# A change to a kernel

A Trainium2 kernel in raw Bass. Each change is traced through the code before it is run; then its result is given, and at the end why.

## The inputs

From the reference program:

~~~python
D_MODEL = 1024
BATCH = 1
SEQ = 1024
DEPTH = 1
DEC_BATCH = 8
DEC_SEQ = 4
PAST_LEN = 1024
PAGE_SIZE = 128
HEAD_DIM = 64
MIX_W = D_MODEL
ATT_W = MIX_W // 2
SB_HEADS = ATT_W // HEAD_DIM
SB_BIAS_INIT = -7.0
CONV_CH = MIX_W - ATT_W
CONV_WIDTH = 31
IN_W = 3 * ATT_W + 2 * CONV_CH
Q_BLOCK = 128
N_EXPERTS = 16
N_EXPERT_GROUPS = 4
EXPERTS_PER_GROUP = N_EXPERTS // N_EXPERT_GROUPS
TOP_K = 2
D_EXPERT = D_MODEL // 2
EPS = 1e-6
kernel_name = 'hymba_stickbreak_conformer_moe_step'
_drawn_inputs = setup_inputs
def setup_inputs(seed: int = 0) -> dict:
    key = jax.random.key(seed)
    ks = jax.random.split(key, 32)
    f32 = jnp.float32
    n_pages = PAST_LEN // PAGE_SIZE
    n_used = DEC_BATCH * n_pages
    n_pool = n_used + n_used // 4
    nrm = lambda k, shape, s: jax.random.normal(k, shape, f32) * s
    page_table = jax.random.permutation(ks[5], n_pool)[:n_used].reshape(DEC_BATCH, n_pages).astype(jnp.int32)
    return {
        'x_prompt': nrm(ks[0], (BATCH, SEQ, D_MODEL), 1.0),
        'x_sample': nrm(ks[1], (DEC_BATCH, DEC_SEQ, D_MODEL), 1.0),
        'cache_k': nrm(ks[2], (DEPTH, n_pool, PAGE_SIZE, SB_HEADS, HEAD_DIM), 1.0),
        'cache_v': nrm(ks[3], (DEPTH, n_pool, PAGE_SIZE, SB_HEADS, HEAD_DIM), 1.0),
        'state_conv': nrm(ks[4], (DEPTH, DEC_BATCH, CONV_WIDTH - 1, CONV_CH), 0.5),
        'page_table': page_table,
        'c_prompt': nrm(ks[6], (BATCH, D_MODEL), 1.0),
        'c_sample': nrm(ks[7], (DEC_BATCH, D_MODEL), 1.0),
        'w_ada': nrm(ks[8], (DEPTH, D_MODEL, 6 * D_MODEL), 0.5 * D_MODEL ** -0.5),
        'b_ada': nrm(ks[9], (DEPTH, 6 * D_MODEL), 0.02),
        'norm_mix': 1.0 + nrm(ks[10], (DEPTH, D_MODEL), 0.05),
        'norm_ffn': 1.0 + nrm(ks[11], (DEPTH, D_MODEL), 0.05),
        'w_in': nrm(ks[12], (DEPTH, D_MODEL, IN_W), D_MODEL ** -0.5),
        'q_norm': 1.0 + nrm(ks[13], (DEPTH, HEAD_DIM), 0.05),
        'k_norm': 1.0 + nrm(ks[14], (DEPTH, HEAD_DIM), 0.05),
        'sb_bias': SB_BIAS_INIT + nrm(ks[25], (DEPTH, SB_HEADS), 0.1),
        'conv_w': nrm(ks[15], (DEPTH, CONV_WIDTH, CONV_CH), CONV_WIDTH ** -0.5),
        'conv_b': nrm(ks[16], (DEPTH, CONV_CH), 0.02),
        'conv_ln_g': 1.0 + nrm(ks[17], (DEPTH, CONV_CH), 0.05),
        'conv_ln_b': nrm(ks[18], (DEPTH, CONV_CH), 0.02),
        'w_out': nrm(ks[19], (DEPTH, MIX_W, D_MODEL), MIX_W ** -0.5),
        'w_router': nrm(ks[20], (D_MODEL, N_EXPERTS), D_MODEL ** -0.5),
        'b_router': nrm(ks[21], (N_EXPERTS,), 0.01),
        'w_gate': nrm(ks[22], (DEPTH, N_EXPERTS, D_MODEL, D_EXPERT), D_MODEL ** -0.5),
        'w_up': nrm(ks[23], (DEPTH, N_EXPERTS, D_MODEL, D_EXPERT), D_MODEL ** -0.5),
        'w_down': nrm(ks[24], (DEPTH, N_EXPERTS, D_EXPERT, D_MODEL), D_EXPERT ** -0.5),
    }
def setup_inputs(seed=0):
    import zlib
    import numpy as np
    out = dict(_drawn_inputs(seed))
    spreads = {}
    factors = {'cache_k': 7.533,
     'cache_v': 5.912,
     'q_norm': 8.0,
     'sb_bias': 6.979,
     'conv_b': 5.156,
     'conv_ln_g': 4.128,
     'conv_ln_b': 8.0}
    for name, (base, spread) in spreads.items():
        noise = np.random.default_rng([zlib.crc32(name.encode()), seed]).standard_normal(out[name].shape)
        drawn = base * np.exp(spread * noise) if base else spread * noise
        out[name] = jnp.asarray(drawn.astype(out[name].dtype))
    for name, factor in factors.items():
        out[name] = (out[name] * factor).astype(out[name].dtype)
    return out
~~~

## The kernel

This version passes the check below. Parts that the changes do not touch are left out, as marked.

~~~python
from contextlib import ExitStack
import concourse.bass as bass
from concourse import mybir
F32 = mybir.dt.float32
BF16 = mybir.dt.bfloat16
I32 = mybir.dt.int32
ALU = mybir.AluOpType
ACT = mybir.ActivationFunctionType
AX_X = mybir.AxisListType.X
P = 128
EPS = 1e-6
NEG = -1.0e30
# ... lines 13 to 15 left out
    def put(self, ins):
        self.n += 1
        ins.then_inc(self.sem, 1)
    def wait(self, back=0):
        if self.n - back > 0:
            self.eng.wait_ge(self.sem, self.n - back)
# ... lines 22 to 25 left out
def decoder_step(nc, x_prompt, x_sample, cache_k, cache_v, state_conv, page_table, c_prompt, c_sample,
# ... lines 27 to 31 left out
    DB, DS = x_sample.shape[:2]
    NS = DB * DS
    NPOOL, PAGE, H, HD = cache_k.shape[1:]
    NPG = page_table.shape[1]
    PAST = NPG * PAGE
    AW = H * HD
    CW, CC = conv_w.shape[1:]
# ... lines 39 to 46 left out
    NPAIR = H // 2
# ... lines 48 to 59 left out
    assert AW == 512 and CC == 512 and D == 1024 and PAGE == P and NS == 32 and F == 512
# ... lines 61 to 63 left out
    qT_d = nc.dram_tensor("qT_d", [NPAIR, P, SEQ], F32).ap()
    kT_d = nc.dram_tensor("kT_d", [NPAIR, P, SEQ], F32).ap()
# ... lines 66 to 79 left out
    with ctx:
        def sb(name, shape, dt=F32):
            return ctx.enter_context(nc.sbuf_tensor(name, shape, dt))
        def sem(name):
            return ctx.enter_context(nc.semaphore(name))
        big = sb("big", [P, 24576])
# ... lines 86 to 90 left out
        identf = sb("identf", [P, P])
        identb = sb("identb", [P, P], BF16)
        causal = sb("causal", [P, P], BF16)
        before = sb("before", [P, P], BF16)
        onesb = sb("onesb", [P, P], BF16)
        q_of_row = sb("q_of_row", [DS, H, DS], BF16)
# ... lines 97 to 104 left out
        pt = sb("pt", [1, DB * NPG], I32)
        st = sb("st", [P, 64])
        qTs = sb("qTs", [P, NPAIR, NS])
        kTs = sb("kTs", [P, NPAIR, NS])
# ... lines 109 to 132 left out
        bank = ctx.enter_context(nc.psum_tensor("bank", [P, 8, 512], F32))
# ... lines 134 to 137 left out
        w_in_sb = big[:, 0:A0].rearrange("p (k n) -> p k n", k=KD)
        c9 = big[0:1 + DB, A0:A0 + D]
        csig = big[0:1 + DB, A0 + D:A0 + 2 * D]
# ... lines 141 to 144 left out
        hrow = big[:, A0:A0 + 2 * D].rearrange("p (s n) -> p s n", s=2)
        hT = big[:, A0 + 2 * D:A0 + 4 * D].rearrange("p (s k n) -> p s k n", s=2, k=KD)
# ... lines 147 to 156 left out
        SX = TAIL + DS
        G0 = NCH * GX
        glu_s = low[:, G0:G0 + NCH * DB * SX].rearrange("p (c b n) -> p c b n", c=NCH, b=DB)
        B0 = G0 + NCH * DB * SX
# ... lines 161 to 164 left out
        ln_a = big[:, 15368:17416].rearrange("p (c n) -> p c n", c=NCH)
        ln_b = big[:, 12288:14336].rearrange("p (c n) -> p c n", c=NCH)
        ln_d = big[:, 14336:14848]
        ln_s = [big[:, 19464:19976], big[:, 14848:15360], big[:, 19976:19976 + NS]]
        stage = big[:, 0:6144].rearrange("p (s w n) -> p s w n", s=2, w=3)
        WIDE = (SEQ, SEQ // 2)
        SG0 = (6144, 6144 + 2 * WIDE[0])
        sig = [[big[:, SG0[w] + h * WIDE[w]:SG0[w] + (h + 1) * WIDE[w]] for h in range(2)] for w in range(2)]
        KP0 = (9216, 9216 + 2 * (WIDE[0] + 1))
        keep = [[big[:, KP0[w] + h * (WIDE[w] + 1):KP0[w] + (h + 1) * (WIDE[w] + 1)] for h in range(2)]
                for w in range(2)]
        AT0 = (12296, 12296 + 2 * WIDE[0])
        aT = [[big[:, AT0[w] + h * WIDE[w]:AT0[w] + (h + 1) * WIDE[w]] for h in range(2)] for w in range(2)]
        O0 = 24576 - NPAIR * TOK
        oT = big[:, O0:].rearrange("p (c n) -> p c n", c=NPAIR)
        KS = PAST // 4
        KN = KS + DS
        S0 = 17416
# ... lines 183 to 195 stand in the diff
        v_pg = low[:, B0:B0 + NPG * AW].rearrange("p (g n) -> p g n", g=NPG)
        w_out_sb = mid[:, :].rearrange("p (k n) -> p k n", k=KD)
        h2T = big[:, 17416:19464].rearrange("p (s k n) -> p s k n", s=2, k=KD)
        sqx = mods[:, :]
        lgT = big[:, 20008:20008 + 2 * P].rearrange("p (s n) -> p s n", s=2)
        lg_strip = bank[:, 6, 2 * P:4 * P].rearrange("p (s n) -> p s n", s=2)
        assert 20008 + 2 * P <= O0 and NT * E <= 2 * P
        x1 = low[:, 0:3 * D].rearrange("p (t n) -> p t n", t=3)
        h2 = [low[:, 3 * D:4 * D], low[:, B0 + 3 * D:B0 + 4 * D]]
        mod2 = low[:, B0:B0 + 3 * D].rearrange("p (w n) -> p w n", w=3)
        gffn = h2[1]
        mod2_s = low[:, G0:G0 + 3 * AC].rearrange("p (w n) -> p w n", w=3)
        gffn_s = low[:, G0 + 3 * AC:G0 + 4 * AC]
# ... lines 209 to 241 left out
        wts = big[:, :].rearrange("p (s n) -> p s n", s=2)
        wg_sb = wts[:, :, 0:4096].rearrange("p s (k n) -> p s k n", k=KD)
        wu_sb = wts[:, :, 4096:8192].rearrange("p s (k n) -> p s k n", k=KD)
        wd_sb = wts[:, :, 8192:12288].rearrange("p s (k n) -> p s k n", k=KF)
        xg = mid[:, 0:2048].rearrange("p (s n) -> p s n", s=2)
        xgT = mid[:, 2048:4096].rearrange("p (s k n) -> p s k n", s=2, k=KD)
        act_t = xt[:, :, 0:F]
        actT = mid[:, 5120:6144].rearrange("p (s k n) -> p s k n", s=2, k=KF)
        y_t = mid[:, 6144:8192].rearrange("p (s n) -> p s n", s=2)
        gate_row = low[:, 0:2 * D].rearrange("p (s n) -> p s n", s=2)
        xb = low[:, 2 * D:4 * D].rearrange("p (s n) -> p s n", s=2)
        phase = sem("phase")
        settled = sem("settled")
        names = ("c_in const_in pool_const c_sig c_silu cT_ps cT_sb st_ps st_sb ada_used rows_done late_used "
                 "late_rows mod1_in modT_ps modT_sb qkw_in "
                 "x_sq x_var x_rstd h_ready hT_ps hT_sb mm_chunk sg_done glu_done qk_sq qk_var qk_rstd qk_scaled "
                 "qk_done v_done post_ps glu_sb q_sb k_sb qkT_st conv_st "
                 "qk_mm keep_done sig_done scan_done a_done at_ps at_sb pv_mm o_sb w_attn_in w_conv_in "
                 "kt_ps kt_act qbd_done s_mm s_keep s_sig s_left s_scan s_a s_at s_at_sb s_pv s_o_all s_o_ps s_o "
                 "h2T_sb lg_mm "
                 "tok_ready col_ready exp_ready tiles_ready "
                 "xg_ps xgT_sb xgT_hi g_mm u_mm g_sig g_act act_done aT_ps aT_sb y_mm y_done x1_st "
                 "v_in dve_c pool_c").split()
        S = {n: sem(n) for n in names}
        first = ("x_sq x_var x_rstd h_ready hT_ps hT_sb mm_chunk sg_done glu_done qk_sq qk_var qk_rstd qk_scaled "
                 "qk_done v_done post_ps glu_sb q_sb").split()
        third = ("ln_mean ln_cent ln_sq ln_var ln_dv ln_std ln_norm ln_sig ln_done mod2_in mix_mm x1_tmp x1_done "
                 "x2_sq x2_var x2_rstd h2_done h2_ps").split()
        S |= {n: S[m] for n, m in zip(third, first, strict=True)}
        routing = {"z_ready": ("s_scan", DB), "mask_ready": ("s_a", DB), "rank_ready": ("s_at", DB),
                   "eq_ready": ("s_left", DB), "part_ready": ("s_keep", 2 * DB), "hot_ready": ("s_at_sb", 2 * DB),
                   "row32_ready": ("s_o_all", DB), "slots_done": ("s_o_ps", DB)}
        merging = {"ln_sum": ("c_silu", 1), "ln_sum2": ("cT_ps", 1), "ln_diag": ("cT_sb", 1), "ln_bc": ("st_ps", 1),
                   "conv_done": ("modT_ps", 2), "row_sum": ("modT_sb", 2), "first_in": ("c_in", 32),
                   "lgT_ps": ("c_sig", 1), "lgT_sb": ("rows_done", 2)}
        S |= {n: S[m] for n, (m, _) in (routing | merging).items()}
        MM_ALL = NCHUNK * NTP + 1
        counted = {"hT_sb": 2 * NT, "mm_chunk": MM_ALL, "post_ps": 3 * NT}
        N0 = {n: counted.get(m, NT) for n, m in zip(third, first, strict=True)}
        N0 |= {n: n0 for n, (_, n0) in (routing | merging).items()}
        ada_in = [sem(f"ada_in{i}") for i in range(NEARLY)]
        late_in = [sem(f"late_in{i}") for i in range(NLBUF)]
        brow_in = [sem(f"brow_in{i}") for i in range(2)]
        rows_stored = [sem(f"rows_stored{i}") for i in range(2)]
        x_in = [sem(f"x_in{i}") for i in range(2)]
        kv_st = [sem(f"kv_st{i}") for i in range(2)]
        stage_in = [sem(f"stage_in{i}") for i in range(2)]
        k_in = ada_in
# ... lines 290 to 330 left out
        U = NPAIR * NTP
        CYCLES = U // 2
        assert NTP == 8 and NPG == 8 and DB == 8 and CYCLES == 2 * DB and KS == 2 * PAGE
# ... lines 334 to 357 left out
        def _(sp):
# ... lines 359 to 363 left out
            sp.dma_start(c9[1:1 + DB, :], c_sample).then_inc(S["c_in"], 16)
# ... lines 365 to 398 left out
            half_b = DB // 2
# ... lines 400 to 403 left out
            for j in range(4):
                const(bs[NS * j:NS * (j + 1), :], bass.AP(sb_bias.tensor, 0, [[1, H], [0, DS], [1, 1]]))
# ... lines 406 to 422 left out
            def store_tile(t):
                s = t % 2
                sp.wait_ge(S["qk_done"], t + 1)
                sp.dma_start(kp_out[t * P:(t + 1) * P, :], qk_t[:, s, AW:]).then_inc(kv_st[s], 16)
# ... lines 427 to 431 left out
                sp.dma_start(qT_d.rearrange("c p n -> p c n")[:, :, t * P:(t + 1) * P],
                             qT_t.rearrange("p (c n) -> p c n", c=NPAIR)).then_inc(S["qkT_st"], 16)
                sp.wait_ge(S["k_sb"], t + 1)
                sp.dma_start(kT_d.rearrange("c p n -> p c n")[:, :, t * P:(t + 1) * P],
                             kT_t.rearrange("p (c n) -> p c n", c=NPAIR)).then_inc(S["qkT_st"], 16)
            def store_sample():
# ... lines 438 to 442 left out
                for j in range(4):
                    sp.dma_start(bass.AP(new_conv_sample.tensor, (TAIL - DS) * CC + j * P,
                                         [[TAIL * CC, DB], [CC, DS], [1, P]]),
# ... lines 446 to 451 left out
            for t in range(NT):
# ... lines 453 to 462 left out
                if t == 2:
                    sp.dma_start(new_conv_sample[0, :, 0:TAIL - DS, :], state_conv[0, :, DS:TAIL, :])\
# ... lines 465 to 484 left out
            with sp.Fori(0, DB) as b:
                pages = []
                for g in range(NPG):
                    pages.append(sp.value_load(pt[0:1, bass.ds(b * NPG + g, 1)], min_val=0, max_val=NPOOL - 1))
                    sp.wait_ge(S["kt_ps"], 8 * b + g + 1)
                    sp.dma_start(k_pg[g], ck[bass.ds(pages[g], 1), :, :]
                                 .rearrange("a p n -> (a p) n")).then_inc(k_in[g], 16)
                sp.wait_ge(S["s_pv"], b + 1)
                for g in range(NPG):
                    sp.dma_start(v_pg[:, g, :], cv[bass.ds(pages[g], 1), :, :].rearrange("a p n -> (a p) n"))\
                        .then_inc(S["v_in"], 16)
                sp.dma_start(v_new, vs_out[bass.ds(b * DS, DS), :]).then_inc(S["v_in"], 16)
# ... lines 497 to 517 left out
            sp.wait_ge(S["s_mm"], DB)
            for k in range(KD):
                sp.dma_start(w_out_sb[:, k, :], w_out[0, k * P:(k + 1) * P, :])\
                    .then_inc(S[("w_attn_in", "w_conv_in")[k // NPAIR]], 16)
            load_x2(0)
            sp.wait_ge(S["s_pv"], DB + 1)
# ... lines 524 to 529 left out
            for w in range(3):
                base = ((2, 4, 3)[w] - 2) * NS * D
                for j in range(4):
                    sp.dma_start(mod2_s[NS * j:NS * (j + 1), w, :],
                                 bass.AP(mods_d.tensor, base + D + AC * j, [[D, DB], [0, DS], [1, AC]]))\
# ... lines 535 to 591 left out
        def _(pool):
            c = Chain(pool, S["pool_c"])
            c.put(pool.memset(identf[:, :], 0.0))
# ... lines 595 to 604 left out
            for m in (identf, identb):
                ins = pool.affine_select(out=m[:, :], in_=m[:, :], compare_op=ALU.not_equal, fill=1.0, base=0,
                                         pattern=[[-1, P]], channel_multiplier=1)
                if m is identf:
# ... lines 609 to 613 left out
            pool.affine_select(out=q_of_row[:, :, :], in_=q_of_row[:, :, :], compare_op=ALU.not_equal, fill=1.0,
                               base=0, pattern=[[0, H], [-1, DS]], channel_multiplier=1)
            for v, base, step in ((ramp_i[:, 0:NC], 0, 1), (ramp_i[:, NC:NC + EG], EG, -1),
                                  (ramp_i[:, NC + EG:NC + EG + E], E, -1),
                                  (ramp_i[:, NC + EG + E:NC + EG + E + NCAP], 0, UR),
                                  (ramp_i[:, NC + EG + E + NCAP:NC + EG + E + NCAP + NT], 1, 1),
                                  (ramp_i[:, NC + EG + E + NCAP + NT:], 1, 1)):
                pool.iota(v, pattern=[[step, v.shape[1]]], base=base, channel_multiplier=0)
            pool.wait_ge(S["pool_const"], 1)
            for j in range(4):
                c.wait()
                own = strip_sum[:, 0:NS]
                c.put(pool.tensor_copy(own, identf[:, 0:NS]) if j == 0 else
                      pool.tensor_tensor(own, own, identf[:, NS * j:NS * (j + 1)], ALU.add))
# ... lines 628 to 633 stand in the diff
            def rstd_x(t):
                pool.wait_ge(S["x_var"], t + 1)
                pool.tensor_tensor(st[:, 2 + t % 2:3 + t % 2], st[:, t % 2:t % 2 + 1], mhalf[:, 0:1], ALU.pow)\
                    .then_inc(S["x_rstd"], 1)
            rstd_x(0)
            rstd_x(1)
            for t in range(NT):
                pool.wait_ge(S["qk_var"], t + 1)
                pool.tensor_tensor(st[:, 32:48], st[:, 16:32], mhalf[:, :], ALU.pow).then_inc(S["qk_rstd"], 1)
                if t + 2 < NT:
                    rstd_x(t + 2)
                pool.wait_ge(S["qk_scaled"], t + 1)
                if t == 0:
                    pool.wait_ge(S["const_in"], 16 * N_CONST)
# ... lines 648 to 652 left out
            y_smp = cvT[:, :, SEQ:TOK].rearrange("p c (b n) -> p c b n", b=DB)
            t_smp = cv_tmp.rearrange("p (c b n) -> p c b n", c=NCH, b=DB)
            def per_channel(k):
                return cw[:, :, k:k + 1].unsqueeze(3).broadcast_to([P, NCH, DB, DS])
            c.put(pool.tensor_tensor(y_smp, glu_s[:, :, :, 0:DS], per_channel(0), ALU.mult))
            for tap in range(1, CW):
                c.put(pool.tensor_tensor(t_smp, glu_s[:, :, :, tap:tap + DS], per_channel(tap), ALU.mult))
# ... lines 660 to 750 left out
        def _(act):
# ... lines 752 to 755 left out
            nc.scalar.activation(cT[:, :, 0:1 + DB],
                                 bank[:, 0, 0:KD * 16].rearrange("p (k n) -> p k n", k=KD)[:, :, 0:1 + DB],
                                 ACT.Copy).then_inc(S["cT_sb"], 1)
# ... lines 759 to 765 left out
            def norm_x(t):
                act.wait_ge(S["x_rstd"], t + 1)
                act.wait_ge(S["x_sq"], t + 1)
                nc.scalar.activation(hrow[:, t % 2, :], xt[:, t % 2, :], ACT.Copy,
                                     scale=st[:, 2 + t % 2:3 + t % 2]).then_inc(S["h_ready"], 1)
            def evac_hT(t):
# ... lines 772 to 776 left out
                for k in range(KD):
                    jb = NS * (k // 2)
                    ins = nc.scalar.activation(hT[:, t % 2, k, :], flat[:, 2560 + k * P:2560 + (k + 1) * P],
                                               ACT.Identity, scale=modT[:, 1, k % 2, jb:jb + 1],
# ... lines 781 to 787 left out
            def evac_const():
                act.wait_ge(S["st_ps"], 1)
                nc.scalar.activation(cw[:, :, 0:CW + 3],
                                     bank[:, 1, 0:NCH * 64].rearrange("p (k n) -> p k n", k=NCH)[:, :, 0:CW + 3],
                                     ACT.Copy).then_inc(S["st_sb"], 1)
                for j in range(2):
                    for ch in range(NCH):
                        nc.scalar.activation(
                            glu_s[:, ch, 4 * j:4 * j + 4, 0:TAIL],
                            bank[:, (2, 7)[j], ch * 120:(ch + 1) * 120].rearrange("p (b n) -> p b n", b=4),
                            ACT.Copy).then_inc(S["st_sb"], 1)
                nc.scalar.activation(nbb[:, :], bb[:, :], ACT.Copy, scale=-1.0)
                nc.scalar.activation(nbs[:, :], bs[:, :], ACT.Copy, scale=-1.0)
            def evac_post(t):
                if t < NTP:
                    act.wait_ge(S["post_ps"], 3 * t + 1)
                    nc.scalar.activation(glu_x[:, :, TAIL + t * P:TAIL + (t + 1) * P],
                                         bank[:, 7, :].rearrange("p (k n) -> p k n", k=NCH), ACT.Copy)\
                        .then_inc(S["glu_sb"], 1)
                    for j, (dst, done) in enumerate(((qT_t, "q_sb"), (kT_t, "k_sb"))):
# ... lines 808 to 810 left out
                        nc.scalar.activation(dst, bank[:, 5 + j, :], ACT.Copy).then_inc(S[done], 1)
                else:
                    act.wait_ge(S["post_ps"], 3 * t + 3)
                    nc.scalar.activation(glu_s[:, :, :, TAIL:],
                                         bank[:, 7, 0:P].rearrange("p (c b n) -> p c b n", c=NCH, b=DB),
                                         ACT.Copy).then_inc(S["glu_sb"], 1)
                    for j, (dst, done) in enumerate(((qTs, "q_sb"), (kTs, "k_sb"))):
                        nc.scalar.activation(dst[:, :, :],
                                             bank[:, 5 + j, 0:P].rearrange("p (k n) -> p k n", k=NPAIR),
                                             ACT.Copy).then_inc(S[done], 1)
            evac_hT(0)
            for t in range(NTP):
# ... lines 823 to 842 left out
                nc.scalar.activation(v_t[:, s, :], bank[:, 4, :], ACT.Copy).then_inc(S["v_done"], 1)
# ... lines 844 to 852 left out
            nc.scalar.activation(v_t[:, s, 0:P], bank[:, 0, 2 * P:3 * P], ACT.Copy).then_inc(S["v_done"], 1)
# ... lines 854 to 856 left out
            act.wait_ge(S["qbd_done"], 1)
            stage_pair(act, 1)
            def sigmoids(i):
# ... lines 860 to 864 left out
                for h in range(2):
# ... lines 866 to 869 left out
                    nc.scalar.activation(keep[w][h][:, first:first + n], bank[:, 2 * (i % 2) + h, 0:n],
                                         ACT.Sigmoid, scale=-(HD ** -0.5),
                                         bias=nbb[:, 2 * pair + h:2 * pair + h + 1]).then_inc(S["keep_done"], 1)
                for h in range(2):
                    if u >= 2:
                        act.wait_ge(S["at_ps"], 2 * (i - 3) + h + 1)
                    nc.scalar.activation(sig[w][h][:, b0 * P:b1 * P], bank[:, 2 * (i % 2) + h, 0:n], ACT.Sigmoid,
                                         scale=HD ** -0.5, bias=bb[:, 2 * pair + h:2 * pair + h + 1])\
                        .then_inc(S["sig_done"], 1)
            def evac_aT(i):
# ... lines 880 to 882 left out
                for h in range(2):
                    act.wait_ge(S["at_ps"], 2 * i + h + 1)
                    nc.scalar.activation(aT[u % 2][h][:, b0 * P:b1 * P], bank[:, TURN_BANK["a", 2 * i + h], 0:(b1 - b0) * P],
                                         ACT.Copy).then_inc(S["at_sb"], 1)
            def evac_page(n):
                act.wait_ge(S["kt_ps"], 8 + n + 1)
                act.wait_ge(S["s_mm"], n // NPG)
                g = n % NPG
                nc.scalar.activation(kT[:, :, g * P:(g + 1) * P],
                                     bank[:, TURN_BANK["k", n], :].rearrange("p (c n) -> p c n", c=NPAIR),
                                     ACT.Copy).then_inc(S["kt_act"], 1)
            def sigmoids_s(b):
                act.wait_ge(S["s_mm"], b + 1)
                act.wait_ge(S["s_at"], b)
                act.wait_ge(S["s_a"], b)
                for dst, scale, bias, done in ((keep_s, -(HD ** -0.5), nbs, "s_keep"), (sig_s, HD ** -0.5, bs, "s_sig")):
                    nc.scalar.activation(dst[:, 0:KS], bank[:, 7, 0:KS], ACT.Sigmoid, scale=scale, bias=bias[:, :])\
                        .then_inc(S[done], 1)
                    nc.scalar.activation(dst[3 * NS:, KS:KS + DS], bank[3 * NS:, 7, KS:KS + DS], ACT.Sigmoid,
# ... lines 902 to 910 stand in the diff
                nc.scalar.activation(oT[:, pair, qb * P:(qb + 1) * P], bank[:, 6, 0:P], ACT.Copy).then_inc(S["o_sb"], 1)
            def ln_square(j):
                c0, n = LN_COLS[j]
                act.wait_ge(S["ln_cent"], N0["ln_cent"] + j + 1)
                if j >= 1:
                    act.wait_ge(S["ln_sum2"], N0["ln_sum2"] + j)
                nc.scalar.activation(ln_a[:, :, 0:n], cvT[:, :, c0:c0 + n], ACT.Square).then_inc(S["ln_sq"], 1)
            sigmoids(0)
            for c in range(CYCLES):
                if c in (5, 9):
                    act.wait_ge(S["pv_mm"], 2 * c - 2)
                    stage_pair(act, (c + 3) // 4)
                sigmoids(3 * c + 1)
# ... lines 924 to 946 left out
            def ln_gate(j):
# ... lines 948 to 951 left out
                for ch in range(NCH):
                    nc.scalar.activation(ln_b[:, ch, 0:n], cvT[:, ch, c0:c0 + n], ACT.Sigmoid,
                                         scale=cw[:, ch, CW + 1:CW + 2], bias=cw[:, ch, CW + 2:CW + 3])\
# ... lines 955 to 962 left out
            def strip_logits(t):
# ... lines 964 to 967 left out
                nc.scalar.activation(lgT[:, t % 2, 0:n], lg_strip[:, t % 2, 0:n], ACT.Copy).then_inc(S["lgT_sb"], 1)
            ln_gate(0)
            for t in range(NT):
# ... lines 971 to 977 left out
                if t < NTP:
                    for j in range(2):
                        nc.scalar.activation(h2T[:, t % 2, 4 * j:4 * j + 4, :],
                                             bank[:, 4 + j, :].rearrange("p (k n) -> p k n", k=4), ACT.Copy)\
                            .then_inc(S["h2T_sb"], 1)
                else:
                    nc.scalar.activation(h2T[:, t % 2, 0:2, :], bank[:, 4, 0:2 * P].rearrange("p (k n) -> p k n", k=2),
                                         ACT.Copy).then_inc(S["h2T_sb"], 2)
                for j, at in LN_AT.items():
                    if t == at:
                        ln_square(j)
                    if t == at + 1:
                        ln_gate(j)
                if t == LN_AT[2] + 1:
                    nc.scalar.activation(st[:, 60:61], mhalf[:, 0:1], ACT.Exp)
            strip_logits(NT - 1)
            join(act, 2)
            act.wait_ge(S["z_ready"], N0["z_ready"] + 1)
            nc.scalar.activation(r_e, r_z, ACT.Exp).then_inc(S["exp_ready"], 1)
            act.wait_ge(S["eq_ready"], N0["eq_ready"] + 1)
            nc.scalar.activation(tile_id[:, :, 0, :], tile_id[:, :, 2, :], ACT.Copy, scale=part[:, 0:1])\
                .then_inc(S["part_ready"], 1)
            act.wait_ge(S["hot_ready"], N0["hot_ready"] + 1)
            nc.scalar.activation(at_row32, at_row, ACT.Copy).then_inc(S["row32_ready"], 1)
            def turned_lo(s):
                nc.scalar.activation(xgT[:, s, 0:4, :],
                                     bank[:, 4, :].rearrange("p (k n) -> p k n", k=4), ACT.Copy)\
                    .then_inc(S["xgT_sb"], 1)
            def gate_sigmoid(s):
                nc.scalar.activation(act_t[:, s, :], bank[:, 2 * s, :], ACT.Sigmoid).then_inc(S["g_sig"], 1)
            act.wait_ge(S["xg_ps"], 1)
            turned_lo(0)
            act.wait_ge(S["g_mm"], 1)
            gate_sigmoid(0)
            act.wait_ge(S["tiles_ready"], 2)
            pairs_used = act.value_load(n_pairs[0:1, 0:1], min_val=1, max_val=MP // 2 - 1)
            def turned_act(t, d):
                act.wait_ge(S["aT_ps"], t + 1)
                act.wait_ge(S["y_mm"], 2 * t + 2)
                nc.scalar.activation(actT[:, d, :, :], bank[:, 4, :].rearrange("p (k n) -> p k n", k=KF), ACT.Copy)\
# ... lines 1018 to 1030 left out
        def _(pe):
            pe.wait_ge(S["pool_const"], 1)
            pe.wait_ge(S["c_silu"], 1)
            for k in range(KD):
                mm = pe.transpose(bank[:, 0, k * 16:k * 16 + 1 + DB], c9[:, k * P:(k + 1) * P],
                                  identf[0:1 + DB, 0:1 + DB])
# ... lines 1037 to 1042 left out
            def turn_rows(w):
                pe.wait_ge(S["rows_done"], w + 1)
                for c in range(2):
                    mm = pe.transpose(bank[:, 7, (2 * w + c) * P:(2 * w + c + 1) * P],
                                      mrow[:, w, c * P:(c + 1) * P], identf[:, :])
# ... lines 1048 to 1061 left out
            def turn_h(t):
# ... lines 1063 to 1068 left out
                for k in range(KD):
                    mm = pe.transpose(bank[:, 5 + k // 4, (k % 4) * P:(k % 4 + 1) * P],
                                      hrow[:, t % 2, k * P:(k + 1) * P], identf[:, :])
                mm.then_inc(S["hT_ps"], 1)
            def turn_post(t):
# ... lines 1074 to 1077 left out
                for ch in range(NCH if t < NTP else 1):
                    mm = pe.transpose(bank[:, 7, ch * P:(ch + 1) * P], glu_t[:, s, ch * P:(ch + 1) * P], identf[:, :])
# ... lines 1080 to 1082 left out
                if t == NTP:
                    pe.wait_ge(S["q_sb"], NTP)
                    pe.wait_ge(S["k_sb"], NTP)
                    for j in range(2):
                        pe.transpose(bank[:, 5 + j, 0:P], qk_t[:, s, j * P:(j + 1) * P], identf[:, :])\
                            .then_inc(S["post_ps"], 1)
                    return
                for j in range(2):
                    for p in range(NPAIR):
                        mm = pe.transpose(bank[:, 5 + j, p * P:(p + 1) * P],
                                          qk_t[:, s, j * AW + p * P:j * AW + (p + 1) * P], identf[:, :])
# ... lines 1094 to 1110 left out
            def turn_const():
                pe.wait_ge(S["const_in"], 16 * N_CONST)
                for ch in range(NCH):
                    pe.transpose(bank[:, 1, ch * 64:ch * 64 + CW + 3], taps_in[0:CW + 3, ch * P:(ch + 1) * P],
                                 identf[0:CW + 3, 0:CW + 3])
                for j in range(2):
                    for ch in range(NCH):
                        mm = pe.transpose(bank[:, (2, 7)[j], ch * 120:(ch + 1) * 120],
                                          state_in[0:120, j, ch * P:(ch + 1) * P], identf[0:120, 0:120])
# ... lines 1120 to 1165 left out
            pe.sem_inc(S["kt_ps"], 8)
            pe.sem_inc(S["s_pv"], 1)
# ... lines 1168 to 1185 left out
            def turn_bank_free(item):
                at = ROUND.index(item)
                if at >= 2:
# ... lines 1189 to 1191 left out
                    elif kind == "k":
                        pe.wait_ge(S["kt_act"], n + 1)
                    else:
                        pe.wait_ge(S["ln_cent"], N0["ln_cent"] + 1)
            def turn_a(i):
                u, b0, b1 = SUB[i]
                for h in range(2):
                    pe.wait_ge(S["a_done"], 2 * i + h + 1)
                    turn_bank_free(("a", 2 * i + h))
                    for kb in range(b0, b1):
                        mm = pe.transpose(bank[:, TURN_BANK["a", 2 * i + h], (kb - b0) * P:(kb - b0 + 1) * P],
                                          sig[u % 2][h][:, kb * P:(kb + 1) * P], identf[:, :])
# ... lines 1204 to 1216 left out
            def turn_page(n):
                b, g = n // NPG, n % NPG
                pe.wait_ge(k_in[g], K0 + 16 * (b + 1))
                turn_bank_free(("k", n))
                for p in range(NPAIR):
                    mm = pe.transpose(bank[:, TURN_BANK["k", n], p * P:(p + 1) * P], k_pg[g][:, p * P:(p + 1) * P],
                                      identf[:, :])
                mm.then_inc(S["kt_ps"], 1)
            def scores_s(b):
                pe.wait_ge(S["kt_act"], NPG * (b + 1))
                if b == 0:
                    pe.wait_ge(S["qbd_done"], 1)
                else:
                    pe.wait_ge(S["s_o"], 2 * b)
                for p in range(NPAIR):
                    for j in range(4):
                        pe.matmul(bank[NS * j:NS * (j + 1), 7, 0:KS], q_bd[:, b, p, :], kT[:, p, j * KS:(j + 1) * KS],
                                  start=(p == 0), stop=(p == NPAIR - 1))
                for p in range(NPAIR):
                    pe.matmul(bank[3 * NS:, 7, KS:KS + DS], q_bd[:, b, p, :], kTs[:, p, b * DS:(b + 1) * DS],
                              start=(p == 0), stop=False)
                pe.matmul(bank[3 * NS:, 7, KS:KS + DS], q_of_row[:, :, :].rearrange("p h i -> p (h i)"),
                          causal[0:DS, 0:DS], start=False, stop=True).then_inc(S["s_mm"], 1)
            def turn_a_s(b):
                pe.wait_ge(S["s_a"], b + 1)
                for i in range(2):
                    pe.transpose(bank[:, 7, i * P:(i + 1) * P], sig_s[:, i * P:(i + 1) * P], identf[:, :])
                pe.transpose(bank[0:DS, 7, 2 * P:3 * P], sig_s[:, KS:KS + DS], identf[:, :]).then_inc(S["s_at"], 1)
# ... lines 1245 to 1262 stand in the diff
                if j >= 1:
                    pe.wait_ge(S["ln_norm"], N0["ln_norm"] + j)
                pe.matmul(bank[:, out_bank, 0:n], mean_of[:, :], ln_s[j][:, 0:n], start=True, stop=True)\
                    .then_inc(S["ln_mean"], 1)
            scores(0)
            for c in range(CYCLES):
                u, b = 2 * c, c // 2
                scores(3 * c + 1)
                if c >= 1:
                    turn_a(3 * c - 1)
                    values(u - 2)
                if c % 2 == 1:
                    turn_a_s(b)
# ... lines 1276 to 1297 left out
            strips_to_o(DB - 1)
            values(U - 1)
            MIX_AT = {t: max(u for u in range(U) if unit(u)[1] == t) + 1 for t in range(NTP)}
            def mix(t, part, halves=(0, 1)):
                if part == 0:
# ... lines 1303 to 1305 left out
                    if t == 0:
                        pe.wait_ge(S["sig_done"], 2 * len(SUB))
                        pe.wait_ge(S["w_attn_in"], 16 * NPAIR)
                else:
                    pe.wait_ge(S["ln_done"], N0["ln_done"] + t // 4 + 1)
                    if t == 0:
                        pe.wait_ge(S["w_conv_in"], 16 * NPAIR)
                cat = oT if part == 0 else cvT
                for cc in halves:
                    for k in range(part * NPAIR, (part + 1) * NPAIR):
                        mm = pe.matmul(bank[:, 2 * (t % 2) + cc, :], cat[:, k % NPAIR, t * P:(t + 1) * P],
# ... lines 1317 to 1319 left out
            def mix_sample():
                pe.wait_ge(S["x1_tmp"], N0["x1_tmp"] + NTP - 1)
                pe.wait_ge(S["s_o"], 2 * DB)
                pe.wait_ge(S["ln_done"], N0["ln_done"] + 3)
                for k in range(KD):
                    cat = oT if k < NPAIR else cvT
                    for j in range(4):
                        mm = pe.matmul(bank[NS * j:NS * (j + 1), 0, 0:AC], cat[:, k % NPAIR, SEQ:TOK],
                                       w_out_sb[:, k, AC * j:AC * (j + 1)], start=(k == 0), stop=(k == KD - 1))
                mm.then_inc(S["mix_mm"], 1)
            def row_sum():
                pe.wait_ge(S["x2_sq"], N0["x2_sq"] + NT)
                pe.matmul(bank[:, 1, 0:1], strip_sum[:, :], st[:, 5:6], start=True, stop=True).then_inc(S["row_sum"], 1)
            def ln_var(j):
                pe.wait_ge(S["ln_sum2"], N0["ln_sum2"] + j + 1)
                if j == 0:
                    pe.wait_ge(S["s_o"], 2 * DB)
# ... lines 1337 to 1344 left out
            def route(t):
# ... lines 1346 to 1348 left out
                for k in range(KD if t < NTP else 2):
                    mm = pe.transpose(bank[:, 4 + k // 4, (k % 4) * P:(k % 4 + 1) * P], h2[t % 2][:, k * P:(k + 1) * P],
                                      identf[:, :])
# ... lines 1352 to 1362 left out
            def router_sum(t):
                n = P if t < NTP else NS
                pe.wait_ge(S["lgT_sb"], N0["lgT_sb"] + t + 1)
                pe.matmul(bank[0:n, 6, t * E:(t + 1) * E], lgT[:, t % 2, 0:n], strip_sum[:, 0:E], start=True, stop=True)\
# ... lines 1367 to 1413 left out
            pe.wait_ge(S["hot_ready"], N0["hot_ready"] + 1)
            pe.wait_ge(S["part_ready"], N0["part_ready"] + 1)
            to_slots(bank[:, 2, 0:2 * MT].rearrange("p (w n) -> p w n", w=2), at_row, lambda a: tile_id[:, a, 0:2, :])
            pe.wait_ge(S["hot_ready"], N0["hot_ready"] + 2)
            pe.wait_ge(S["row32_ready"], N0["row32_ready"] + 1)
            to_slots(bank[:, 3, 0:MT].unsqueeze(1), at_row32, lambda a: tile_w[:, a, :].unsqueeze(1))
            def turn_x(s):
                for k in range(KD):
                    mm = pe.transpose(bank[:, 4 + k // 4, (k % 4) * P:(k % 4 + 1) * P],
                                      xg[:, s, k * P:(k + 1) * P], identf[:, :])
# ... lines 1424 to 1433 left out
            def turn_act(s):
                for k in range(KF):
                    mm = pe.transpose(bank[:, 4, k * P:(k + 1) * P], act_t[:, s, k * P:(k + 1) * P], identf[:, :])
# ... lines 1437 to 1490 left out
        def _(dve):
# ... lines 1492 to 1503 left out
            def sample_hT():
# ... lines 1505 to 1507 left out
                per_seq = [modT[:, w, :, :].rearrange("p c (j b) -> p c j b", j=4)[:, :, :, 1:1 + DB] for w in range(2)]
                for cb in range(2):
                    src = flat[:, 2560:2560 + D].rearrange("p (j c b n) -> p j c b n", j=4, c=2, n=DS)[:, :, cb, 0:DB, :]
                    dst = hT[:, t % 2, :, :].rearrange("p (j c) (b n) -> p j c b n", c=2, n=DS)[:, :, cb, 0:DB, :]
                    c.put(V.tensor_tensor(dst, src, per_seq[1][:, cb].unsqueeze(3).broadcast_to([P, 4, DB, DS]),
                                          ALU.mult))
                    c.wait()
                    V.tensor_tensor(dst, dst, per_seq[0][:, cb].unsqueeze(3).broadcast_to([P, 4, DB, DS]),
# ... lines 1516 to 1627 left out
            c.put(V.memset(keep_s[:, KS:], 1.0))
            c.put(V.memset(sig_s[:, KS:], 0.0))
            c.put(V.memset(left[3 * NS:, :], 1.0))
            c.wait()
            for h in range(H):
                pp = slice(64 * (h % 2), 64 * (h % 2) + 64)
                c.put(V.tensor_copy(q_bd[pp, :, h // 2, h * DS:(h + 1) * DS],
                                    qTs[pp, h // 2, :].rearrange("p (b n) -> p b n", b=DB)))
            c.wait()
            dve.sem_inc(S["qbd_done"], 1)
# ... lines 1638 to 1647 left out
                    kept = keep[w][h][:, first + b0 * P:end][:, ::-1]
                    V.tensor_tensor_scan(kept, kept, kept, 1.0, ALU.mult, ALU.bypass).then_inc(S["scan_done"], 1)
            def weigh(i):
                u, b0, b1 = SUB[i]
                K, w = keys(u), u % 2
                first = WIDE[w] - K + 1
                for h in range(2):
                    dve.wait_ge(S["sig_done"], 2 * i + h + 1)
                    dve.wait_ge(S["scan_done"], 2 * i + h + 1)
                    V.tensor_tensor(sig[w][h][:, b0 * P:b1 * P], sig[w][h][:, b0 * P:b1 * P],
                                    keep[w][h][:, first + b0 * P:first + b1 * P], ALU.mult).then_inc(S["a_done"], 1)
            def stick_s(b):
                dve.wait_ge(S["s_keep"], 2 * b + 2)
# ... lines 1661 to 1676 stand in the diff
                V.tensor_copy(aT_s[:, 0:2 * P], bank[:, 7, 0:2 * P]).then_inc(S["s_at_sb"], 1)
                V.tensor_copy(aT_s[0:DS, 2 * P:3 * P], bank[0:DS, 7, 2 * P:3 * P]).then_inc(S["s_at_sb"], 1)
            def evac_o_s(b):
                dve.wait_ge(S["s_o_ps"], b + 1)
                own = bank[:, 7, 0:NPAIR * 2 * DS].rearrange("p (c n) -> p c n", c=NPAIR)
                for hh in range(2):
                    pp = slice(64 * hh, 64 * hh + 64)
                    V.tensor_copy(oT[pp, :, SEQ + b * DS:SEQ + (b + 1) * DS], own[pp, :, DS * hh:DS * hh + DS])\
                        .then_inc(S["s_o"], 1)
            def conv_tap(tap):
                n0 = SEQ - 2 * P
                for ch in range(NCH):
                    out, x = cvT[:, ch, n0:SEQ], glu_x[:, ch, n0 + tap:SEQ + tap]
# ... lines 1690 to 1725 left out
            evac_o_s(DB - 1)
# ... lines 1727 to 1743 left out
            def ln_diag(j):
                dve.wait_ge(S["ln_std"], N0["ln_std"] + j + 1)
                for i, (c0, n) in enumerate(LN_BLOCKS[j]):
                    V.tensor_scalar(ln_d[0:n, c0:c0 + n], identf[0:n, 0:n], st[0:n, 20 + i:21 + i], float(CC),
# ... lines 1748 to 1916 left out
                m = min(n, MB)
                exps = r_te[:, 0:2 * n].rearrange("p (x t) -> p x t", x=2)
                held = held[:, :].rearrange("p (t x) -> p t x", x=2)
                for x, m in ((0, n), (1, min(n, MB))):
                    c.put(V.tensor_reduce(exps[:, x, 0:m], ends[:, x, 0:m], AX_X, ALU.add))
                c.wait()
                for x, m in ((0, n), (1, min(n, MB))):
                    c.put(V.tensor_scalar(exps[:, x, 0:m], exps[:, x, 0:m], E - 1.0, None, ALU.min))
                c.wait()
                for x, m in ((0, n), (1, min(n, MB))):
                    c.put(V.tensor_copy(held[:, 0:m, x], exps[:, x, 0:m]))
                c.wait()
            experts_of(NFIRST, first_exp)
            dve.sem_inc(S["tiles_ready"], 1)
            V.tensor_tensor(tile_id[:, :, 2, :], row(unit_no, 2 * NT, NC), r_unit.unsqueeze(2).broadcast_to([P, 2 * NT, NC]),
                            ALU.is_equal).then_inc(S["eq_ready"], 1)
            dve.wait_ge(S["eq_ready"], N0["eq_ready"] + 1)
            c.put(V.tensor_tensor(tile_id[:, :, 1, :], tile_id[:, :, 2, :],
                                  tile_1.unsqueeze(2).broadcast_to([P, 2 * NT, NC]), ALU.mult))
            op(V.tensor_tensor(at_row, row(unit_no[:, 0:UR], 2 * NT, UR), r_row.unsqueeze(2).broadcast_to([P, 2 * NT, UR]),
                               ALU.is_equal))
            dve.sem_inc(S["hot_ready"], 1)
            op(V.tensor_tensor(r_hs, r_hot, r_e.rearrange("p t e -> p (t e)").unsqueeze(1).broadcast_to([P, 2, NT * E]),
                               ALU.mult))
            op(V.tensor_reduce(wgt[:, :, :].rearrange("p j t -> p (j t)"), r_hs.rearrange("p j (t e) -> p (j t) e", e=E),
                               AX_X, ALU.add))
            op(V.tensor_tensor(r_a, wgt[:, 0, :], wgt[:, 1, :], ALU.add))
            op(V.reciprocal(r_b, r_a))
            op(V.tensor_tensor(r_w.rearrange("p (j t) -> p j t", j=2), wgt[:, :, :], r_b.unsqueeze(1).broadcast_to([P, 2, NT]),
                               ALU.mult))
            dve.wait_ge(S["slots_done"], N0["slots_done"] + 1)
            for half, n in ((slice(0, UR), MT), (slice(UR, P), MB)):
                c.put(V.tensor_copy(r_tok[half, 0:n], bank[half, 2, 0:n]))
# ... lines 1950 to 1958 left out
            dve.sem_inc(S["hot_ready"], 1)
# ... lines 1960 to 1969 left out
            op(V.tensor_scalar(idx[:, :, 3], idx[:, :, 2], DS.bit_length() - 1, None, ALU.arith_shift_right))
# ... lines 1971 to 2053 left out
~~~

## The check

Each version is built for the chip and then run in the instruction-level simulator with its race detector on. The run must end, and the outputs must be finite and agree with the reference within bounds. A version can fail by a data race, a semaphore race, a deadlock, NaN or inf, wrong values, a read of memory that it has not written, or a refusal by the build. The simulator fills memory that was never written with NaN and refuses most reads of bytes that still belong to an earlier tile.

## Change 1, to the kernel above

~~~diff
--- before.py
+++ after.py
@@ -183,13 +183,14 @@
         keep_s = big[:, S0:S0 + KN + 1]
         sig_s = big[:, S0 + 264:S0 + 264 + KN]
         aT_s = big[:, S0 + 528:S0 + 528 + 3 * P]
-        o_all = big[:, S0 + 912:S0 + 912 + AW]
+        o_all = big[:, S0 + 912:S0 + 912 + P]
         left = big[:, S0 + 1552:S0 + 1553]
         cv_tmp = big[:, S0 + 1560:S0 + 1560 + P]
         assert S0 + 1560 + P <= O0
         v_new = xt[0:DS, 1, 0:AW]
         q_bd = xt[:, 0, :].rearrange("p (b c n) -> p b c n", b=DB, c=NPAIR)
         strip_sum = sb("strip_sum", [P, P])
+        own_rows = sb("own_rows", [P, NS])
         kT = mid[:, 0:NPAIR * PAST].rearrange("p (c n) -> p c n", c=NPAIR)
         k_pg = [v[:, n0 + g * AW:n0 + (g + 1) * AW]
                 for v, n0 in ((big, 15368), (mid, NPAIR * PAST)) for g in range(NPG // 2)]
@@ -628,6 +629,9 @@
             c.wait()
             for j in range(1, 4):
                 c.put(pool.tensor_copy(strip_sum[:, NS * j:NS * (j + 1)], strip_sum[:, 0:NS]))
+            for p in range(NPAIR):
+                r0 = NS * p + 2 * DS * p
+                c.put(pool.tensor_copy(own_rows[:, 2 * DS * p:2 * DS * (p + 1)], identf[:, r0:r0 + 2 * DS]))
             c.wait()
             pool.iota(part_i[:, :], pattern=[[0, 1]], base=0, channel_multiplier=1).then_inc(S["pool_const"], 1)
             pool.wait_ge(S["pool_const"], 2)
@@ -902,9 +906,8 @@
                                          scale=scale, bias=bias[3 * NS:, :]).then_inc(S[done], 1)
             def evac_o_all(b):
                 act.wait_ge(S["s_pv"], b + 2)
-                act.wait_ge(S["s_left"], b + 1)
                 act.wait_ge(S["s_o_ps"], b)
-                nc.scalar.activation(o_all, bank[:, 7, :], ACT.Copy, scale=left).then_inc(S["s_o_all"], 1)
+                nc.scalar.activation(o_all, bank[:, 7, 0:P], ACT.Copy).then_inc(S["s_o_all"], 1)
             def evac_o(u):
                 pair, qb = unit(u)
                 act.wait_ge(S["pv_mm"], u + 1)
@@ -1245,18 +1248,18 @@
             def values_s(b):
                 pe.wait_ge(S["v_in"], 16 * (NPG + 1) * (b + 1))
                 pe.wait_ge(S["s_at_sb"], 2 * (b + 1))
-                for i in range(2):
-                    for j in range(4):
-                        mm = pe.matmul(bank[NS * j:NS * (j + 1), 7, :], aT_s[:, i * P + NS * j:i * P + NS * (j + 1)],
-                                       v_pg[:, 2 * j + i, :], start=(i == 0), stop=(i == 1 and j < 3))
-                pe.matmul(bank[3 * NS:, 7, :], aT_s[0:DS, 2 * P + 3 * NS:3 * P], v_new, start=False, stop=True)\
-                    .then_inc(S["s_pv"], 1)
+                for g in range(NPG):
+                    i, j = g % 2, g // 2
+                    for p in range(NPAIR):
+                        pe.matmul(bank[NS * p:NS * (p + 1), 7, 0:P], aT_s[:, i * P + NS * j:i * P + NS * (j + 1)],
+                                  v_pg[:, g, p * P:(p + 1) * P], start=(g == 0), stop=False)
+                for p in range(NPAIR):
+                    mm = pe.matmul(bank[NS * p:NS * (p + 1), 7, 0:P], aT_s[0:DS, 2 * P + 3 * NS:3 * P],
+                                   v_new[:, p * P:(p + 1) * P], start=False, stop=True)
+                mm.then_inc(S["s_pv"], 1)
             def strips_to_o(b):
                 pe.wait_ge(S["s_o_all"], b + 1)
-                for p in range(NPAIR):
-                    mm = pe.matmul(bank[:, 7, p * 2 * DS:(p + 1) * 2 * DS], o_all[:, p * P:(p + 1) * P],
-                                   strip_sum[:, p * 2 * DS:(p + 1) * 2 * DS], start=True, stop=True)
-                mm.then_inc(S["s_o_ps"], 1)
+                pe.matmul(bank[:, 7, 0:NS], o_all, own_rows[:, :], start=True, stop=True).then_inc(S["s_o_ps"], 1)
             def ln_mean(j, out_bank):
                 n = LN_COLS[j][1]
                 pe.wait_ge(S["ln_sum"], N0["ln_sum"] + LN_SUMMED[j])
@@ -1661,16 +1664,15 @@
                 kept = keep_s[:, 0:KN][:, ::-1]
                 V.tensor_tensor_scan(kept, kept, kept, 1.0, ALU.mult, ALU.bypass).then_inc(S["s_scan"], 1)
                 dve.wait_ge(S["s_scan"], b + 1)
-                dve.wait_ge(S["s_o_all"], b)
                 strip = [slice(NS * j, NS * (j + 1)) for j in range(4)]
                 c.put(V.tensor_copy(left[strip[2], :], keep_s[strip[3], 0:1]))
-                dve.wait_ge(S["s_sig"], 2 * b + 2)
-                V.tensor_tensor(sig_s, sig_s, keep_s[:, 1:KN + 1], ALU.mult).then_inc(S["s_a"], 1)
                 c.wait()
                 c.put(V.tensor_tensor(left[strip[1], :], left[strip[2], :], keep_s[strip[2], 0:1], ALU.mult))
                 c.wait()
-                V.tensor_tensor(left[strip[0], :], left[strip[1], :], keep_s[strip[1], 0:1], ALU.mult)\
-                    .then_inc(S["s_left"], 1)
+                c.put(V.tensor_tensor(left[strip[0], :], left[strip[1], :], keep_s[strip[1], 0:1], ALU.mult))
+                c.wait()
+                dve.wait_ge(S["s_sig"], 2 * b + 2)
+                V.scalar_tensor_tensor(sig_s, sig_s, left, keep_s[:, 1:KN + 1], ALU.mult, ALU.mult).then_inc(S["s_a"], 1)
             def evac_a_s(b):
                 dve.wait_ge(S["s_at"], b + 1)
                 dve.wait_ge(S["s_pv"], b + 1)
~~~

### Trace

1. Hunks in order.
 - Setup: `o_all` shrinks from 512 to 128 columns at `S0 + 912`; new SBUF tensor `own_rows` [128, 32] F32.
 - Pool: four `tensor_copy` from `identf` into `own_rows`.
 - ACT `evac_o_all`: drops the wait on `s_left` and `scale=left`; reads `bank[:, 7, 0:P]`.
 - PE `values_s`: accumulates pair p into partitions 32p..32p+31, columns 0:128 of bank 7; `s_pv` now on the last matmul of the `v_new` loop. PE `strips_to_o`: one matmul with `own_rows`, incrementing `s_o_ps`.
 - DVE `stick_s`: drops the wait on `s_o_all`, drops `.then_inc(S["s_left"], 1)`, moves the `s_sig` wait down, and folds `left` into `scalar_tensor_tensor`, which increments `s_a`.

2. Shape and space. `o_all` covers S0+912..S0+1039, inside its old range, and `left` at S0+1552 is untouched. `own_rows` adds 128 bytes per partition. The other sizes are partly left out, so no total can be formed, but the growth is small.

3. `own_rows` contents. `r0 = NS * p + 2 * DS * p` gives 0, 40, 80, 120; the last slice is `identf[:, 120:128]`, in bounds. Destination columns are 0:8, 8:16, 16:24, 24:32, so all 32 are written. Column 8p+i holds a one at row 40p+i, which is row 8p+i of strip p. Rows in a strip follow `h * DS`, so rows 8p..8p+7 are heads 2p and 2p+1. The selection is the right one.

4. Is `own_rows` ordered before the PE reads it? The copies are `c.put`, followed by `c.wait()`, then the iota that increments `pool_const`, then `pool.wait_ge(S["pool_const"], 2)`. `rstd_x(0)` comes after that wait. `x_rstd` leads to `h_ready` on ACT and from there to the transposes of `hrow` and all later attention work. `identf` is complete by then too: the pool waits for `pool_const` 1 before it reads it. `strip_sum`, which the old `strips_to_o` read, was finished at the same `c.wait()`. This closes.

5. `values_s`. For g=0, (i,j)=(0,0): lhsT is `aT_s[:, 0:32]` and rhs is `v_pg[:, 0, p*128:...]`. For g=3, (1,1): `aT_s[:, 160:192]` with page 3. For g=7, (1,3): `aT_s[:, 224:256]` with page 7. The old code used page `2 * j + i`, the same mapping. `start=(g == 0)` is issued once per p. Does p=1's start erase p=0's bits? The Trainium skill's PSUM page puts the zero region at the bank times the quadrants written, and each p has its own quadrant, so no. The `v_new` terms take K=4 rows of `aT_s[0:DS, 352:384]`, [4, 32], against `v_new[:, p*128:...]`, [4, 128], accumulating in quadrant p. Operands start at partition 0 and outputs at 0/32/64/96, which is legal. Matmuls complete in program order (Trainium skill, TensorE page), so the increment on p=3 covers the rest.

6. Result of the strips. Quadrant p row r, column m holds pair p's output for query row r. `strips_to_o` gives out[m, 8p+i] = `o_all[40p+i, m]`. `evac_o_s` reads `own[pp, :, DS * hh:DS * hh + DS]` from columns viewed as 4 by 8: for hh=1, partitions 64..127, local columns 4..7, head 2p+1. The values match.

7. Summing all strips in one PSUM group requires each strip's factor beforehand. `left` is 1.0 in strip 3 from the memset, keep_s[strip 3, 0] in strip 2, and products in strips 1 and 0. `scalar_tensor_tensor(sig_s, sig_s, left, keep_s[:, 1:KN + 1], ...)` forms sig * left * keep. Shapes are [128, 260], [128, 1], [128, 260], all F32 in SBUF and starting at partition 0. The algebra equals the old factor applied after the values.

8. Is `left` stale when read as a pointer scalar on the same engine? The VectorE page warns of this. The third write is `c.put`, then `c.wait()` comes before the read, so it closes. The scan result is guarded by `dve.wait_ge(S["s_scan"], b + 1)`.

9. Does dropping `dve.wait_ge(S["s_o_all"], b)` expose `left`? ACT no longer reads it. The only readers are DVE instructions. The final reader for b signals `s_a`; the PE's `turn_a_s` waits on it, and `evac_a_s(b)` waits on `s_at` b+1 before the next `stick_s`. `sigmoids_s(b)` waits `s_a` >= b before rewriting `keep_s`, and `s_a` now follows every read of `keep_s[:, 0:1]`. Both close.

10. `evac_o_all` still waits `s_pv` b+2 (one preload from `pe.sem_inc(S["s_pv"], 1)`) and `s_o_ps` b, so the rewrite of `o_all` waits for the matmul that read it. This closes.

11. Counts of the touched semaphores, which are reused later through `routing`:
 - `s_a`: one per b, 8 total; `mask_ready` has base DB=8. Agrees.
 - `s_o_all` and `s_o_ps`: one per b, 8 each; `row32_ready` and `slots_done` have base 8. Agree.
 - `s_left`: the line `V.tensor_tensor(left[strip[0], :], ...).then_inc(S["s_left"], 1)` gave 8. It is gone. The table still reads `"eq_ready": ("s_left", DB)`, and no hunk alters it. Does anything else supply those 8?

12. Follow `eq_ready`. `S |= {n: S[m] ...}` makes `S["eq_ready"]` the `s_left` semaphore and `N0["eq_ready"]` = 8. DVE issues `V.tensor_tensor(tile_id[:, :, 2, :], ...).then_inc(S["eq_ready"], 1)` and then `dve.wait_ge(S["eq_ready"], N0["eq_ready"] + 1)`, a wait for 9. In the passing kernel that was 8 + 1 = 9. After the change the eight `stick_s` calls add nothing, so the value is 1. The diff adds no increment elsewhere. An unseen increment would also have stood in the passing version, where base 8 was already met by the removed line; it would have to supply 8 extra unnoticed to rescue this. The printed lines leave DVE at 1 < 9.

13. ACT has `act.wait_ge(S["eq_ready"], N0["eq_ready"] + 1)` before writing `tile_id[:, :, 0, :]`, also waiting for 9. The PE waits for `hot_ready` N0+1, which DVE increments only after its stuck wait, and for `part_ready` from ACT. All three stop, and nothing later can raise the semaphore because the DVE queue itself is blocked.

14. Could something fail earlier? Steps 3 to 10 close the sample attention path on ordering, legality and values. The missing increments are unconditional, so the stop comes on every schedule, in the routing phase after attention. Forecast: the kernel builds and runs through attention, then hangs on `eq_ready`, waiting for 9 with the semaphore at 1. No competing fault was found before it.

Verdict before the run: it deadlocks (chance of passing: 2 in 100).

### Result

The version deadlocked.

~~~text
DeadlockException: Deadlock detected!
simulate(): machine quiescent with 13 timeline(s) still parked — deadlock:
  The program has branches, so an instruction said to be still to come may never run.
  Core 0: ACT is stuck at I-2969 (Activation, kernel.py:1001): s_left (Sem157) is 1 and must be >= 9. Everything found on this core that adds to it has run; DVE I-9019 (TensorTensor, kernel.py:1933) is the last in program order.
  Core 0: DVE is stuck at I-9021 (TensorTensor, kernel.py:1936): s_left (Sem157) is 1 and must be >= 9. Everything found on this core that adds to it has run; DVE I-9019 (TensorTensor, kernel.py:1933) is the last in program order.
  Core 0: PE is stuck at I-6421 (EventSemaphore, just b
~~~

## Trying a fix

Steps 11 to 13 found this: `s_left` (Sem157) is `eq_ready`, left at 1, while ACT and DVE ask for 9. The PE's part of the message is cut off. The repair sets the base to 0, because no `stick_s` increment precedes routing; the other routing bases still match.

~~~diff
--- before.py
+++ after.py
@@ -271,5 +271,5 @@
         S |= {n: S[m] for n, m in zip(third, first, strict=True)}
         routing = {"z_ready": ("s_scan", DB), "mask_ready": ("s_a", DB), "rank_ready": ("s_at", DB),
-                   "eq_ready": ("s_left", DB), "part_ready": ("s_keep", 2 * DB), "hot_ready": ("s_at_sb", 2 * DB),
+                   "eq_ready": ("s_left", 0), "part_ready": ("s_keep", 2 * DB), "hot_ready": ("s_at_sb", 2 * DB),
                    "row32_ready": ("s_o_all", DB), "slots_done": ("s_o_ps", DB)}
         merging = {"ln_sum": ("c_silu", 1), "ln_sum2": ("cT_ps", 1), "ln_diag": ("cT_sb", 1), "ln_bc": ("st_ps", 1),
~~~

Both `eq_ready` waits now ask for 1, which the `tile_id[:, :, 2, :]` compare supplies, so ACT, DVE and then PE can go on. No instruction or space is added. The run had already reached routing, past the changed attention code, without a reported race. The remaining risk is a left-out use of `eq_ready` with a fixed count, or wrong values, which the deadlock would have hidden. Both look unlikely. Chance of passing: 93 in 100.

The patched version passed the check.

The run confirms the cause and the forecast: with base 0, the one increment of the `tile_id[:, :, 2, :]` instruction meets both waits, and the outputs agree with the reference. The patched version was not run on a chip. The patch cures the fault, since both waits still order their reads after that write. It adds no wait and gives up no part of the change. The printed lines show no other place to mend.

## Why change 1 failed

The rule comes from the code: a reused semaphore's base should equal the increments its earlier use really makes. A base above that number can leave a wait unmet, as here; a base below it can let a wait pass early, which is safe only where something else gives the order. Before the change, the eight calls of `stick_s` made exactly the DB increments that the table assumed, so each wait counted those and the one of the routing phase. On a chip the unpatched waits would never be met either, so the kernel would hang there too (not run).

The trace in hindsight. The forecast was right. Steps 11 to 13 decided it, and they hold. Step 12 set aside an unseen increment by argument; the message settles that doubt by naming the last increment and the value. The pass of the patched version, with the attention hunks unchanged, supports steps 3 to 10 in the simulator.

To carry over. When a change removes or adds a semaphore increment, look for later phases that reuse that semaphore under another name with a fixed base count, and recount the base.
